# A change to a kernel

A Trainium2 kernel in raw Bass for eight cores. Each change is traced through the code before it is run; then its result is given, and at the end why.

## The inputs

From the reference program:

~~~python
D_MODEL = 1024
BATCH = 8
SEQ = 2048
DEPTH = 2
DEC_BATCH = 128
DEC_SEQ = 8
PAST_LEN = 16384
PAGE_SIZE = 128
MIX_WIDTH = D_MODEL
POOL_WIDTH = MIX_WIDTH // 2
CONV_WIDTH = MIX_WIDTH - POOL_WIDTH
POOL_WINDOWS = (2, 4, 8, 16)
N_POOL_GROUPS = len(POOL_WINDOWS)
POOL_GC = POOL_WIDTH // N_POOL_GROUPS
POOL_BUF = max(POOL_WINDOWS) - 1
CONV_K = 3
CONV_BUF = CONV_K - 1
N_CONV_HEADS = 8
D_FF = 4 * D_MODEL
PLE_DIM = 256
IN_COLS = POOL_WIDTH + 3 * CONV_WIDTH
EPS = 1e-6
kernel_name = "hybrid_pool_shortconv_decoder_step"
def setup_inputs(seed: int = 0) -> dict:
    key = jax.random.key(seed)
    ks = jax.random.split(key, 24)
    n = lambda k, s, sc=1.0: jax.random.normal(k, s, jnp.float32) * sc
    return {
        "x_prompt": n(ks[0], (BATCH, SEQ, D_MODEL)),
        "x_sample": n(ks[1], (DEC_BATCH, DEC_SEQ, D_MODEL)),
        "state_pool": n(ks[2], (DEPTH, DEC_BATCH, POOL_BUF, POOL_WIDTH)),
        "state_conv": n(ks[3], (DEPTH, DEC_BATCH, CONV_BUF, CONV_WIDTH)),
        "p_prompt": n(ks[4], (DEPTH, BATCH, SEQ, PLE_DIM)),
        "p_sample": n(ks[5], (DEPTH, DEC_BATCH, DEC_SEQ, PLE_DIM)),
        "norm_mix": 1.0 + n(ks[6], (DEPTH, D_MODEL), 0.05),
        "w_in": n(ks[7], (DEPTH, D_MODEL, IN_COLS), D_MODEL ** -0.5),
        "pool_w": n(ks[8], (DEPTH, N_POOL_GROUPS, POOL_GC, POOL_GC), POOL_GC ** -0.5),
        "pool_scale": 1.0 + n(ks[9], (DEPTH, POOL_WIDTH), 0.1),
        "conv_w": n(ks[10], (DEPTH, CONV_K, CONV_WIDTH), CONV_K ** -0.5),
        "conv_b": n(ks[11], (DEPTH, CONV_WIDTH), 0.02),
        "w_out": n(ks[12], (DEPTH, MIX_WIDTH, D_MODEL), MIX_WIDTH ** -0.5),
        "norm_mlp": 1.0 + n(ks[13], (DEPTH, D_MODEL), 0.05),
        "w_up": n(ks[14], (DEPTH, D_MODEL, D_FF), D_MODEL ** -0.5),
        "w_down": n(ks[15], (DEPTH, D_FF, D_MODEL), D_FF ** -0.5),
        "norm_ple": 1.0 + n(ks[16], (DEPTH, D_MODEL), 0.05),
        "w_ple_gate": n(ks[17], (DEPTH, D_MODEL, D_MODEL), D_MODEL ** -0.5),
        "w_ple_proj": n(ks[18], (DEPTH, PLE_DIM, D_MODEL), PLE_DIM ** -0.5),
        "norm_f": 1.0 + n(ks[19], (D_MODEL,), 0.05),
    }
~~~

## The kernel

This version passes the check below. Parts that the changes do not touch are left out, as marked.

~~~python
import numpy as np
from contextlib import ExitStack
import concourse.bass as bass
import concourse.mybir as mybir
from concourse.bass_utils import run_bass_kernel_spmd
F32 = mybir.dt.float32
BF16 = mybir.dt.bfloat16
AF = mybir.ActivationFunctionType
ALU = mybir.AluOpType
NCORES = 8
D = 1024
KT = 8
SEQ = 2048
NS = 128
NSEQ = 16
DSEQ = 8
DEPTH = 2
# ... lines 18 to 21 left out
CONV_BUF = 2
# ... lines 23 to 25 left out
TW = [512, 512, 512, 512, 128]
TOFF = [0, 512, 1024, 1536, 2048]
NTOK = SEQ + NS
NT = 5
SMP = 4
NSLOT = 9
# ... lines 32 to 47 left out
ADDED_TO = {1: (0, 0), 2: (0, 0), 6: (0, 1), 3: (0, 1), 4: (1, 0), 5: (1, 1), 7: (1, 1)}
COMPLETES = {2: (0, 0), 3: (0, 1), 4: (1, 0), 7: (1, 1)}
# ... lines 50 to 55 left out
    kind, l, q, p, two = group
# ... lines 57 to 62 left out
    kind, l, q, p, mp, i = key
# ... lines 64 to 68 left out
def sums_on_vector(group, j):
    ahead = neighbour(group, -1)
    return j == 3 if ahead is None else ahead[0] == "uprod"
def completing(kind, l, q, c, t):
    p, mp = t // 2, c // 2
    return (kind, l, q, p, mp, {v: i for i, v in COMPLETES.items()}[c % 2, t % 2])
def gate_order(l):
    alone = lambda t: [(c, t) for c in range(KT)]
    woven = []
# ... lines 78 to 83 stand in the diff
        order += [(0, k), (1, k)]
        if k >= 2:
            order += [(2, i) for i in (range(3) if k == 2 else [k])]
    return order + [(3, k) for k in range(KT)]
def on_pool(c, t):
    return t != SMP and c % 2 == 0
def first_square_on_vector(t, k):
    return k in {0: (1, 3, 5, 7), 1: (1, 5, 7)}.get(t, ())
# ... lines 92 to 94 left out
    return shared(nm) and k in ((1, 3, 5) if nm[2] == 2 else (1, 4, 6))
# ... lines 96 to 108 left out
BLOCKS = weight_blocks()
BLOCK_NO = {b: i for i, b in enumerate(BLOCKS)}
def block_of(key):
    kind, l = key[0], key[1]
# ... lines 113 to 115 left out
    if kind in ("up", "down"):
        return (kind, l, key[2] * 4 + key[3] // 2)
    if kind in ("uprod", "prod"):
# ... lines 119 to 126 left out
def bunched(nm):
    return nm in (("mix", 1, SMP), ("fin", DEPTH - 1, SMP))
class Plan:
    def __init__(self):
        self.now, self.later, self.n = 0.0, [], 0
        self.bank, self.prior, self.held = {}, {}, set()
        self.next_bank, self.occupant, self.open = 0, [None] * 8, set()
        self.closed, self.oldest = [0.0] * 8, False
        self.steps = {}
        self.at = None
        self.slot, self.loads, self.slot_user, self.free = {}, {}, [None] * NSLOT, [True] * NSLOT
        self.before_load = {}
        self.issued, self.limit = 4, 4
        self.sums, self.rooted, self.waiting = {}, {}, {}
        self.lay_out()
    def take_bank(self, key, hold=False):
        if self.oldest:
            self.next_bank = min((b for b in range(8) if b not in self.held and b not in self.open), key=lambda b: self.closed[b])
        while self.next_bank in self.held:
            self.next_bank = (self.next_bank + 1) % 8
        b = self.next_bank
        self.next_bank, self.closed[b] = (b + 1) % 8, self.now
        self.bank[key], self.prior[key], self.occupant[b] = b, self.occupant[b], key
        if hold:
            self.held.add(b)
        if key[0] in ("in", "out", "up", "down", "gate", "ple"):
            self.slot_user[self.slot[block_of(key)]] = key
        return b
    def more(self, limit=None):
# ... lines 156 to 179 left out
    def after(self, ahead, fn):
        self.n += 1
        self.later.append((self.now + ahead, self.n, fn))
# ... lines 183 to 191 left out
        self.now = to
# ... lines 193 to 198 left out
    def unit(self, key, t, n=KT):
        self.at = key
        self.advance(n * (TW[t] / 2400.0 + 0.0025))
    def follow(self, nm, k, wait, lag, pace, gap=1.5, then=None, head=None, slow=0.0, late=0.3, behind=None):
        t = nm[2]
        gathered = gathers(nm)
        def square():
            self.put("sq", nm, k)
            if bunched(nm):
                if k == KT - 1:
                    self.after(lag, lambda: stat(None))
            elif reduced(nm):
                if k == KT - 1:
# ... lines 212 to 218 stand in the diff
            if k == KT - 1:
                self.after(8.7 + slow, lambda: stat(None))
        def reduce():
            self.put("sum", nm)
            self.after(lag - 0.3, lambda: stat(None))
        def give_back(b):
            self.held.discard(b)
            self.closed[b] = self.now
        def applies(ahead):
            def one(i):
                self.put("apply", nm, i)
                if applied_on_pool(nm, i):
# ... lines 231 to 237 stand in the diff
                        self.put("store", t)
            for i in range(KT):
                self.after(ahead + i * pace, lambda i=i: one(i))
        def stat(k):
            if ("stat", nm) not in self.bank:
                self.take_bank(("stat", nm), hold=True)
            self.put("stat", nm, k)
            self.sums[nm] = self.sums.get(nm, 0) + 1
            if self.sums[nm] < (1 if gathered or reduced(nm) or bunched(nm) else KT):
                return
            if head:
                assert head not in self.rooted
                self.waiting.setdefault(head, []).append((nm, applies))
                return
            others = self.waiting.get(nm, [])
            self.rooted[nm] = [nm] + [o for o, _ in others]
            self.put("root", nm)
            if then:
                for _, other in others:
                    other(gap)
                applies(gap + (4.0 if others else 0.0))
            else:
# ... lines 260 to 266 stand in the diff
        for l in range(DEPTH):
            self.in_stage(l)
            self.out_stage(l)
            self.mlp_stage(l)
            self.gate_stage(l)
        self.at = "end"
# ... lines 273 to 294 left out
        self.at = ("first", "lead", 1)
# ... lines 296 to 300 left out
        self.at = ("first", "end", 1)
# ... lines 302 to 310 left out
        self.at = ("in", 0, "b", 1, 3)
# ... lines 312 to 350 left out
    def mlp_stage(self, l):
        keys = mlp_keys(l)
        last = {block_of(key): key for key in keys}
        self.oldest = True
        for k in range(KT):
# ... lines 356 to 362 stand in the diff
                self.take_bank(key)
                if key[:3] == ("down", l, 3):
                    self.follow(("ple", l, SMP), key[3], 2.0, 8.0, 5.0, gap=6.0, late=5.0)
            else:
                kind, _, q, p, mp, i = key
                chain = ({"uprod": "uchain", "prod": "chain"}[kind], l, q, p, mp, CHAIN[i])
                if i in (1, 5, 2):
                    self.open.add(self.take_bank(chain))
                self.slot_user[self.slot[block_of(key)]] = key
                if i in WEIGHT_SUM_OF:
                    self.slot_user[self.slot[("sum", l, mp % 2)]] = key
            self.at = key
            if not small:
                follower = neighbour(group_of(key), 1)
                if mp % 2 and i in WEIGHT_SUM_OF and follower and follower[3] == 0:
                    self.put("sums", follower, WEIGHT_SUM_OF[i])
                for j in tokens.get(key, ()):
                    for half in range(2):
                        self.put("tokens", "uprod", l, 0, 1, j, half)
# ... lines 382 to 387 stand in the diff
            if last[block_of(key)] == key:
                self.done_with(block_of(key))
            if key == ("down", l, 3, KT - 1, SMP):
                for k in range(KT):
                    self.follow(("ple", l, 0), k, 12.0 + 6.0 * k, 5.0, 5.0, gap=6.0, slow=3.0)
# ... lines 393 to 421 stand in the diff
class Signal:
    def __init__(self, nc, es, name, known, by=1):
        self.sem, self.name, self.by, self.n = es.enter_context(nc.semaphore(name)), name, by, 0
        self.known, self.seen = None if known is None else known[name], {}
    def up(self, key=None):
        self.n += self.by
        self.seen[key] = self.n
        return self.by
    def at(self, key):
        return 1 if self.known is None else self.known[key]
def program(known):
# ... lines 433 to 455 left out
    plan = PLAN
    bank, steps, loads = plan.bank, plan.steps, plan.loads
    es = ExitStack()
    with es:
        sb = lambda name, shape, dt: es.enter_context(nc.sbuf_tensor(name, shape, dt))
        h = [sb(f"h{t}", [128, KT, TW[t]], F32) for t in range(NT)]
        xn = [sb(f"xn{t}", [128, KT, TW[t]], BF16) for t in range(NT)]
        fm_all = sb("fm", [128, KT * NTOK], BF16)
        fm = [fm_all[:, KT * TOFF[t]:KT * (TOFF[t] + TW[t])].rearrange("p (k n) -> p k n", k=KT) for t in range(NT)]
        ring = sb("ring", [128, NSLOT, KT * 256], BF16)
        pE = sb("pE", [128, 2176], F32)
        pT = pE[:].bitcast(BF16).rearrange("p (k n) -> p k n", k=2)
# ... lines 468 to 482 left out
        ps = [es.enter_context(nc.psum_tensor(f"ps{i}", [128, 512], F32)) for i in range(8)]
        af = lambda off, n: arena[:, off:off + n]
        E_T = [pE[:, i * 528:(i + 1) * 528] for i in range(4)]
        T_T = [af(0, 528), af(528, 528)]
        CV_T = [af(1056, 516), af(1572, 516)]
        Z_T = af(2088, 512)
        in_pE, in_arena = pE[:].bitcast(BF16), arena[:].bitcast(BF16)
        spare = fm_all[:, KT * TOFF[2]:KT * TOFF[4]]
        TOKENS = {"uprod": {1: in_pE[:, 0:2048], 2: in_pE[:, 2048:4096], 4: in_arena[:, 0:2048]},
# ... lines 492 to 498 stand in the diff
        first_sq = [sqf[:, i, :].bitcast(BF16)[:, j * 512:j * 512 + 512] for j in range(2) for i in range(3)]
        first_sq += [fm[t][:, k, :] for t in (2, 3) for k in (2, 3)]
        made = []
        def signal(name, by=1):
            made.append(Signal(nc, es, name, known, by))
            return made[-1]
        full = signal("full")
        sq, root, cE, cCV, zf, part, relu, fsq, sig, fold, scaled = [signal(n) for n in ("sq", "root", "cE", "cCV", "zf", "part", "relu", "fsq", "sig", "fold", "scaled")]
        sqv, xnd, cvp, win, tap, hres, tsum, whole, fsv, wsv, prod, pws, summed = [signal(n) for n in ("sqv", "xnd", "cvp", "win", "tap", "hres", "tsum", "whole", "fsv", "wsv", "prod", "pws", "summed")]
        const, add, eh_in, eh_out, kE, kS, kCV, cvh, hpool, rooted, wsum = [signal(n) for n in ("const", "add", "eh_in", "eh_out", "kE", "kS", "kCV", "cvh", "hpool", "rooted", "wsum")]
# ... lines 509 to 513 left out
        vec_in, cvh_in, eh_load, pw_in, p_load = [signal(n, 16) for n in ("vec_in", "cvh_in", "eh_load", "pw_in", "p_load")]
# ... lines 515 to 524 left out
        def weight_sum(l, j, mp=None):
# ... lines 526 to 532 left out
        def weight_sum_last_used(e, group, j, mps):
            was = neighbour(group, -1)
            if was is None:
                e.wait_ge(full.sem, full.at(plan.before_load["sum", group[1], 0]))
                e.wait_ge(full.sem, full.at(plan.before_load["sum", group[1], 1]))
                return
            for mp in mps:
                e.wait_ge(full.sem, full.at(was[:4] + (was[4][mp % 2], {1: 5, 2: 6, 3: 7, 4: 3}[j])))
            if was[3] == 0:
                e.wait_ge(sum_out[j - 1].sem, sum_out[j - 1].at(was))
        def weight_sums(e, group, j):
            kind, l, q, p, two = group
            for mp in two:
# ... lines 546 to 548 left out
                square = lambda j: weight_sum(l, j, mp).rearrange("p (k n) -> p k n", k=4)
# ... lines 550 to 562 left out
                e.tensor_tensor(out=square(j), in0=a, in1=b, op=op).then_inc(done.sem, done.up(at))
# ... lines 564 to 568 left out
        def token_sum(j, kind, p, k, n=1):
# ... lines 570 to 572 left out
        def squared(l, q, c, t):
# ... lines 574 to 642 left out
        g_keys = [("gate", l, c, t) for l in range(DEPTH) for c, t in gate_order(l)]
        g_turns = {u: i for i, u in enumerate(g_keys)}
        p_keys = [u for u in g_keys if on_pool(u[2], u[3])]
        p_turns = {u: i for i, u in enumerate(p_keys)}
        last_in = lambda l: (l, 3, 3)
        def tensor_program(e):
            def bank_free(key):
                prior = plan.prior[key]
                if prior is not None and prior[0] != "warm":
                    s, at = read_by(prior)
                    e.wait_ge(s.sem, s.at(at))
            def weights_in(key, cc):
                blk = block_of(key)
                s = slot_in[plan.slot[blk]]
                e.wait_ge(s.sem, s.at(blk))
                if cc and BLOCK_NO[blk] < 4:
                    e.wait_ge(late_in[BLOCK_NO[blk]].sem, late_in[BLOCK_NO[blk]].at(blk))
            def product(key, cc, act, t, ready=None, n=KT):
                b, tw, blk = bank[key], TW[t], block_of(key)
                bank_free(key)
                for k in range(n):
                    if ready:
                        ready(k)
                    mm = e.matmul(ps[b][:, 0:tw], lhsT=wcol(blk, cc, k), rhs=act[t][:, k, :], start=k == 0, stop=k == n - 1)
# ... lines 667 to 671 left out
            def warm(i, n):
                key = ("warm", i)
                bank_free(key)
                for _ in range(n):
                    mm = e.matmul(ps[bank[key]][:, 0:128], lhsT=ones[:], rhs=ones[:], start=True, stop=True)
                mm.then_inc(full.sem, full.up(key))
            def sum_squares(nm, q, first, last, k=None):
                b, tw = bank[("stat", nm)], TW[nm[2]]
                mm = e.matmul(ps[b][:, 0:tw], lhsT=ones[:], rhs=q[:, 0:tw], start=first, stop=last)
                mm.then_inc(full.sem, full.up(("stat", nm, k)))
            def behind(key):
                for step in steps.get(key, ()):
                    if step[0] == "stat":
                        nm, k = step[1], step[2]
                        if k is None:
                            bank_free(("stat", nm))
                            if bunched(nm):
                                e.wait_ge(sq.sem, sq.at((nm, KT - 1)))
                                for i in range(KT):
                                    sum_squares(nm, sqs[:, i, :], i == 0, i == KT - 1, None if i == KT - 1 else i)
                                continue
                            if reduced(nm):
                                e.wait_ge(summed.sem, summed.at(nm))
                                sum_squares(nm, ssum, True, True)
                                continue
                            e.wait_ge(add.sem, add.at((nm, KT - 1)))
                            sum_squares(nm, sqa[:, gathered.index(nm) % 2, :], True, True)
                        else:
                            if k == 0:
                                bank_free(("stat", nm))
                            e.wait_ge(sq.sem, sq.at((nm, k)))
                            sum_squares(nm, sqs[:, k, :] if nm[2] == SMP else xn[0 if nm[0] == "fin" else nm[2]][:, k, :], k == 0, k == KT - 1, None if k == KT - 1 else k)
                    elif step[0] == "fold":
                        _, l, i, gp = step
                        blk = ("out", l, i)
                        s = slot_in[plan.slot[blk]]
                        bank_free(step)
                        if gp == 0:
                            e.wait_ge(s.sem, s.at(blk))
                            e.wait_ge(pws.sem, pws.at(l))
                        for gg in range(2):
                            g = 2 * gp + gg
                            mm = e.matmul(ps[bank[step]][:, gg * 256:gg * 256 + 256], lhsT=pwb[:, g, :],
                                          rhs=ring[:, plan.slot[blk], g * 256:g * 256 + 256], start=True, stop=True)
                        mm.then_inc(full.sem, full.up(step))
# ... lines 717 to 736 left out
            def lead(t, order):
                for i, k in order:
# ... lines 739 to 743 left out
                    if i == 0:
                        e.wait_ge(xnd.sem, xnd.at((("mix", 0, t), k)))
                    mm = e.matmul(ps[bank[key]][:, 0:512], lhsT=wcol(block_of(key), 0, k), rhs=xn[t][:, k, :], start=k == 0, stop=k == KT - 1)
                    if k == KT - 1:
                        mm.then_inc(full.sem, full.up(key))
            def share(key):
# ... lines 750 to 778 left out
                for k in range(4):
# ... lines 780 to 782 left out
                        w = weight_part(blk, 1 if i == 4 else 0, 0 if i == 1 else 1)[:, k, :]
                    if i in TOKEN_SUM_OF:
                        act = token_sum(TOKEN_SUM_OF[i], kind, p, k)
                    else:
# ... lines 787 to 792 stand in the diff
                first_sums(("mix", 0, 0), k, k + 2)
                warm(1 + k // 2, (8, 8, 8, 30)[k // 2])
            lead(0, arrival())
            in_unit(0, "u", 1, 0)
# ... lines 797 to 799 left out
            first_sums(("mix", 0, SMP), 0, KT)
# ... lines 801 to 815 left out
            for l in range(DEPTH):
# ... lines 817 to 837 left out
                for key in mlp_keys(l):
                    if key[0] in ("uprod", "prod"):
                        share(key)
                    else:
                        _, _, q, c, t = key
                        if c % 2 == 0:
                            weights_in(key, 0)
                        if key[0] == "down" and c == 0:
                            e.wait_ge(fsq.sem, fsq.at(("up", l, q, KT - 1, t)))
# ... lines 847 to 864 stand in the diff
            def take_root(nms):
                for nm in nms:
                    b, tw = bank[("stat", nm)], TW[nm[2]]
                    e.wait_ge(full.sem, full.at(("stat", nm, KT - 1 if nm[:2] == ("mix", 0) else None)))
                    e.activation(out=ps[b][:, 0:tw], in_=ps[b][:, 0:tw], func=AF.Ln, scale=1.0 / D, bias=EPS).then_inc(root.sem, root.up(("ln", nm)))
                for nm in nms:
                    b, tw = bank[("stat", nm)], TW[nm[2]]
                    e.wait_ge(root.sem, root.at(("ln", nm)))
                    if shared(nm):
                        if nm[2] == 3:
                            e.wait_ge(st_nps.sem, st_nps.at(DEPTH - 1))
                        e.activation(out=root_copy[nm[2]], in_=ps[b][:, 0:tw], func=AF.Exp, scale=-0.5).then_inc(root.sem, root.up(("copy", nm)))
                        e.wait_ge(root.sem, root.at(("copy", nm)))
                    e.activation(out=ps[b][:, 0:tw], in_=ps[b][:, 0:tw], func=AF.Exp, scale=-0.5).then_inc(root.sem, root.up(nm))
            def behind(key):
                for step in steps.get(key, ()):
                    if step[0] == "sq":
                        nm, k = step[1], step[2]
                        t = nm[2]
                        s, at = norm_input(nm, k)
                        e.wait_ge(s.sem, s.at(at))
                        if t == SMP:
                            e.activation(out=sqs[:, k, :], in_=h[t][:, k, :], func=AF.Square).then_inc(sq.sem, sq.up((nm, k)))
                            continue
                        if not gathers(nm):
                            if k == 0 and nm[0] == "fin":
                                e.wait_ge(full.sem, full.at(("gate", DEPTH - 1, KT - 1, 0)))
                            e.activation(out=xn[0 if nm[0] == "fin" else t][:, k, :], in_=h[t][:, k, :], func=AF.Square).then_inc(sq.sem, sq.up((nm, k)))
                            continue
                        freed = square_freed(nm, k)
                        if freed:
                            e.wait_ge(add.sem, add.at(freed))
                        e.activation(out=sqf[:, square_place(nm, k), :], in_=h[t][:, k, :], func=AF.Square).then_inc(sq.sem, sq.up((nm, k)))
                    elif step[0] == "root":
                        take_root(plan.rooted[step[1]])
                    elif step[0] == "scale":
                        nm, k = step[1], step[2]
                        y = yt[nm[2] % 2][:, k, :]
                        e.wait_ge(rooted.sem, rooted.at((nm, k)))
                        e.activation(out=y, in_=y, func=AF.Identity, scale=vcol(norm_column(nm) + k)).then_inc(scaled.sem, scaled.up((nm, k)))
                    elif step[0] == "fold":
                        _, l, i, gp = step
                        e.wait_ge(full.sem, full.at(step))
                        e.activation(out=ring[:, plan.slot[("out", l, i)], gp * 512:gp * 512 + 512], in_=ps[bank[step]][:], func=AF.Copy).then_inc(fold.sem, fold.up(step))
            def first_squares(nm, ks):
# ... lines 910 to 914 left out
                for k in ks:
                    e.wait_ge(x_part(t, k).sem, 16)
                    n = 8 * t + k
                    if n >= 10:
                        m = n - 10
                        e.wait_ge(full.sem, full.at(("stat", ("mix", 0, m // 8), m % 8)))
                    e.activation(out=first_sq[n % 10], in_=h[t][:, k, :], func=AF.Square).then_inc(sq.sem, sq.up((nm, k)))
            def copy_u(x):
                l, g, t = x
                b, tw = bank[("in", l, "u", g, t)], TW[t]
                e.wait_ge(full.sem, full.at(("in", l, "u", g, t)))
# ... lines 926 to 932 left out
                if t == SMP:
                    e.activation(out=e_tok(E_of(x))[:, :, POOL_BUF:ER], in_=rows(ps[b][:, 0:tw]), func=AF.Copy).then_inc(cE.sem, cE.up(x))
                else:
                    e.activation(out=E_of(x)[:, HE:HE + tw], in_=ps[b][:, 0:tw], func=AF.Copy).then_inc(cE.sem, cE.up(x))
            def copy_c(x):
                l, g, t = x
                b, tw = bank[("in", l, "c", g, t)], TW[t]
                e.wait_ge(full.sem, full.at(("in", l, "c", g, t)))
# ... lines 941 to 945 left out
                if x == (1, 0, 0):
                    e.wait_ge(prod.sem, prod.at((0, 7, 3)))
                    e.wait_ge(hpool.sem, hpool.at((0, 6, 3)))
                if t == SMP:
                    e.activation(out=cv_tok(CV_of(x))[:, :, CONV_BUF:CR], in_=rows(ps[b][:, 0:tw]), func=AF.Copy).then_inc(cCV.sem, cCV.up(x))
                else:
                    e.activation(out=CV_of(x)[:, CONV_BUF:CONV_BUF + tw], in_=ps[b][:, 0:tw], func=AF.Copy).then_inc(cCV.sem, cCV.up(x))
# ... lines 953 to 1002 left out
            for l in range(DEPTH):
# ... lines 1004 to 1017 left out
                def copy_part(key):
# ... lines 1019 to 1022 left out
                    if group:
                        _, _, wq, wp, two = group
                        dm, dt = COMPLETES[{1: 2, 5: 7, 6: 3}[i]]
# ... lines 1026 to 1034 left out
                    e.wait_ge(full.sem, full.at(key))
                    e.activation(out=PART[mp % 2][i], in_=ps[bank[("uchain", l, q, p, mp, CHAIN[i])]][:], func=AF.Copy).then_inc(part.sem, part.up(key))
                def relu_squared(q, p, two, i):
                    dm, dt = COMPLETES[i]
                    t = PAIRS[p][dt]
                    for mp in two:
                        key = ("uprod", l, q, p, mp, i)
                        if i == 4:
                            e.wait_ge(full.sem, full.at(key))
# ... lines 1044 to 1048 left out
                    for mp in two:
# ... lines 1050 to 1052 left out
                        e.activation(out=tokens_of("prod", p)[dt][:, 2 * mp + dm, :], in_=x, func=AF.Square).then_inc(fsq.sem, fsq.up(("up", l, q, 2 * mp + dm, t)))
                for key in mlp_keys(l):
# ... lines 1055 to 1062 left out
                    elif key[0] == "up":
                        _, _, q, c, t = key
                        x = ps[bank[key]][:, 0:TW[t]]
                        e.wait_ge(full.sem, full.at(key))
                        e.activation(out=x, in_=x, func=AF.Relu).then_inc(relu.sem, relu.up(key))
                        e.wait_ge(relu.sem, relu.at(key))
                        e.activation(out=fm[t][:, c, :], in_=x, func=AF.Square).then_inc(fsq.sem, fsq.up(key))
                    behind(key)
                for c, t in gate_order(l):
# ... lines 1072 to 1080 stand in the diff
                    behind(key)
            behind("end")
        def vector_program(e):
            def apply(nm, k):
                name, l, t = nm
                b, tw = bank[("stat", nm)], TW[t]
# ... lines 1087 to 1097 left out
            def behind(key):
                for step in steps.get(key, ()):
                    if step[0] == "apply" and not applied_on_pool(step[1], step[2]):
                        apply(step[1], step[2])
                    elif step[0] == "tokens":
                        token_sums(*step[1:])
                    elif step[0] == "sums" and sums_on_vector(step[1], step[2]):
                        weight_sums(e, *step[1:])
                    elif step[0] == "sum":
                        nm = step[1]
                        e.wait_ge(sq.sem, sq.at((nm, KT - 2)))
                        e.tensor_reduce(out=ssum7, in_=sqs[:, 0:KT - 1, :].rearrange("p k n -> p n k"), axis=mybir.AxisListType.X, op=ALU.add).then_inc(summed.sem, summed.up())
                        e.wait_ge(sq.sem, sq.at((nm, KT - 1)))
                        e.wait_ge(summed.sem, summed.n)
                        e.tensor_tensor(out=ssum[:], in0=ssum7, in1=sqs[:, KT - 1, :], op=ALU.add).then_inc(summed.sem, summed.up(nm))
# ... lines 1113 to 1135 left out
            def product_cv(x):
                l, g, t = x
                b, tw = bank[("in", l, "v", g, t)], TW[t]
                e.wait_ge(cCV.sem, cCV.at(x))
                e.wait_ge(full.sem, full.at(("in", l, "v", g, t)))
                if t == SMP:
                    c3 = cv_tok(CV_of(x))[:, :, CONV_BUF:CR]
                    e.tensor_tensor(out=c3, in0=c3, in1=rows(ps[b][:, 0:tw]), op=ALU.mult).then_inc(cvp.sem, cvp.up(x))
                else:
                    c2 = CV_of(x)[:, CONV_BUF:CONV_BUF + tw]
                    e.tensor_tensor(out=c2, in0=c2, in1=ps[b][:, 0:tw], op=ALU.mult).then_inc(cvp.sem, cvp.up(x))
            def windows(x):
                l, g, t = x
                tw, w = TW[t], 2 << g
# ... lines 1150 to 1165 left out
                if t == SMP or g == 1:
# ... lines 1167 to 1169 left out
                    for i in range(g + 1):
# ... lines 1171 to 1173 left out
                        e.tensor_tensor(out=T[:, v:n], in0=src[:, v:n], in1=src[:, v - sh:n - sh], op=ALU.add).then_inc(win.sem, win.up())
                        src = T
                else:
# ... lines 1177 to 1180 left out
                    e.tensor_tensor_scan(out=src[:, HE:n], data0=E[:, HE:n], data1=E[:, HE - w:n - w], initial=carryS[:, g:g + 1] if t else 0.0,
                                         op0=ALU.add, op1=ALU.subtract).then_inc(win.sem, win.up(("scan",) + x))
# ... lines 1183 to 1191 left out
            def rest_of_conv(x):
# ... lines 1193 to 1204 left out
                if t == SMP:
                    e.tensor_tensor(out=rows(fm[t][:, 4 + g, :]), in0=cv_tok(Z_T)[:, :, 0:DSEQ], in1=rows(ps[b][:, 0:TW[t]]), op=ALU.mult).then_inc(tap.sem, tap.up(("y",) + x))
                else:
                    e.tensor_tensor(out=fm[t][:, 4 + g, :], in0=Z_T[:, 0:TW[t]], in1=ps[b][:, 0:TW[t]], op=ALU.mult).then_inc(tap.sem, tap.up(("y",) + x))
# ... lines 1209 to 1216 left out
            def first_square(t, k):
                n = 8 * t + k
                e.wait_ge(x_part(t, k).sem, 16)
                if n >= 10:
                    m = n - 10
                    e.wait_ge(full.sem, full.at(("stat", ("mix", 0, m // 8), m % 8)))
                e.tensor_tensor(out=first_sq[n % 10], in0=h[t][:, k, :], in1=h[t][:, k, :], op=ALU.mult).then_inc(sqv.sem, sqv.up((("mix", 0, t), k)))
# ... lines 1224 to 1255 left out
            for l in range(DEPTH):
# ... lines 1257 to 1268 left out
                def residual(key, c, t):
                    e.wait_ge(full.sem, full.at(key))
                    e.tensor_tensor(out=h[t][:, c, :], in0=h[t][:, c, :], in1=ps[bank[key]][:, 0:TW[t]], op=ALU.add).then_inc(hres.sem, hres.up(key))
# ... lines 1272 to 1274 left out
                def whole_part(key):
# ... lines 1276 to 1278 left out
                    e.wait_ge(full.sem, full.at(key))
                    e.tensor_tensor(out=x, in0=x, in1=ps[bank[("uchain", l, q, p, mp, CHAIN[i])]][:], op=ALU.add).then_inc(whole.sem, whole.up(key))
# ... lines 1281 to 1284 left out
                    e.scalar_tensor_tensor(out=fm[0][:, 2 * mp, :], in0=x, scalar=0.0, in1=x, op0=ALU.max, op1=ALU.mult).then_inc(fsv.sem, fsv.up(("up", l, q, 2 * mp, t)))
                def add_product(key):
                    _, _, q, p, mp, i = key
                    dm, dt = ADDED_TO[i]
# ... lines 1289 to 1291 left out
                    e.wait_ge(full.sem, full.at(key))
                    e.tensor_tensor(out=x, in0=x, in1=ps[bank[("chain", l, q, p, mp, CHAIN[i])]][:], op=ALU.add).then_inc(hres.sem, hres.up(key))
                if l + 1 < DEPTH:
                    scale_pool_w(l + 1, Z_T)
                for key in mlp_keys(l):
# ... lines 1297 to 1311 left out
                    else:
# ... lines 1313 to 1315 left out
                        elif i not in (3, 2):
                            add_product(key)
                            if (mp, i) in ((1, 5), (0, 6)):
                                token_sums("prod", l, q, p, 3, 0 if i == 5 else 1)
                            elif i == 7:
                                token_sums("prod", l, q, p, 4, mp)
                        elif (mp, i) == (1, 2):
                            for late in (3, 2):
# ... lines 1324 to 1333 stand in the diff
                        i = p_turns[key]
                        if i >= 2:
                            e.wait_ge(hpool.sem, hpool.at(p_keys[i - 2][1:]))
                        e.tensor_tensor(out=TMP_T[i % 2][:, 0:tw], in0=G, in1=ps[b2][:, 0:tw], op=ALU.mult).then_inc(prod.sem, prod.up((l, c, t)))
                    else:
# ... lines 1339 to 1345 stand in the diff
                kind, l, i = blk
                s = plan.slot[blk]
                user = plan.before_load[blk]
                if user:
                    e.wait_ge(full.sem, full.at(user))
                if kind == "in":
                    dst, src = ring[:, s, :].rearrange("p (c n) -> p c n", c=2), w_in[l, i].rearrange("c p n -> p c n")
# ... lines 1353 to 1356 left out
            def behind(key):
                for step in steps.get(key, ()):
                    if step[0] == "add" and step[2]:
                        nm, k = step[1], step[2]
                        n = gathered.index(nm)
                        acc = sqf[:, square_place(nm, 0), :]
                        e.wait_ge(sq.sem, sq.at((nm, k)))
                        if k > 1:
                            e.wait_ge(add.sem, add.at((nm, k - 1)))
                        out = acc
                        if k == KT - 1:
                            out = sqa[:, n % 2, :]
                            if n >= 2:
                                e.wait_ge(full.sem, full.at(("stat", gathered[n - 2], None)))
                        e.tensor_tensor(out=out, in0=acc, in1=sqf[:, square_place(nm, k), :], op=ALU.add).then_inc(add.sem, add.up((nm, k)))
                    elif step[0] == "apply" and applied_on_pool(step[1], step[2]):
                        nm, k = step[1], step[2]
                        t = nm[2]
                        s = st_y[2 * (t % 2) + k // 4]
                        e.wait_ge(root.sem, root.at(("copy", nm)))
                        e.wait_ge(s.sem, s.at(stored_before[t]))
                        e.tensor_tensor(out=yt[t % 2][:, k, :], in0=h[t][:, k, :], in1=root_copy[t], op=ALU.mult).then_inc(rooted.sem, rooted.up((nm, k)))
                    elif step[0] == "sums":
                        if not sums_on_vector(step[1], step[2]):
                            weight_sums(e, *step[1:])
                for blk in loads.get(key, ()):
                    load(blk)
            def head_u(x):
# ... lines 1385 to 1388 left out
                if l == 1 and u_at[x] - u_at[(1, 0, 0)] < 4:
                    e.wait_ge(full.sem, full.at(("ple", 0, 7, 3)))
# ... lines 1391 to 1399 left out
            def tail_u(x):
# ... lines 1401 to 1408 left out
                e.tensor_copy(out=carryE[:, g, :], in_=E_of(x)[:, TW[t]:TW[t] + HE]).then_inc(kE.sem, kE.up(x))
            def head_cv(x):
# ... lines 1411 to 1414 left out
                if x == (1, 0, 0):
                    e.wait_ge(prod.sem, prod.at((0, 7, 3)))
                    e.wait_ge(hpool.sem, hpool.at((0, 6, 3)))
# ... lines 1418 to 1426 left out
            def tail_cv(x):
# ... lines 1428 to 1435 left out
                e.tensor_copy(out=carryCV[:, g, :], in_=CV_of(x)[:, TW[t]:TW[t] + CONV_BUF]).then_inc(kCV.sem, kCV.up(x))
            def keep_sum(x):
                l, g, t = x
                if g >= 2 and t < 3:
# ... lines 1440 to 1442 left out
                    e.tensor_copy(out=carryS[:, g:g + 1], in_=T_T[g % 2][:, HE + TW[t] - 1:HE + TW[t]]).then_inc(kS.sem, kS.up(x))
# ... lines 1444 to 1453 left out
            for cc in range(2):
                for i in range(4):
# ... lines 1456 to 1458 left out
                    e.dma_start(out=ring[:, i, o], in_=w_in[l, n, cc]).then_inc(s.sem, s.up(BLOCKS[i]))
# ... lines 1460 to 1467 left out
            for l in range(DEPTH):
# ... lines 1469 to 1482 left out
                for c, t in by_tile():
                    behind(("out", l, c, t))
                for key in mlp_keys(l):
                    behind(key)
# ... lines 1487 to 1498 stand in the diff
                src = x_s if t == SMP else x_p[t]
                n = KT // len(x_in[t])
                for i, s in enumerate(x_in[t]):
                    e.dma_start(out=h[t][:, i * n:i * n + n, :], in_=src[:, i * n:i * n + n, :]).then_inc(s.sem, s.up(0))
            def store_y(t):
                i, nm = t % 2, ("fin", DEPTH - 1, t)
                n = 2 if shared(nm) else 4
                dst = y_s if t == SMP else y_p[t]
                for lo in range(0, KT, n):
# ... lines 1508 to 1513 left out
                    e.dma_start(out=dst[:, lo:lo + n, :], in_=yt[i][:, lo:lo + n, 0:TW[t]]).then_inc(s.sem, s.up(t))
            def behind(key):
                for step in steps.get(key, ()):
                    if step[0] == "store":
                        store_y(step[1])
# ... lines 1519 to 1528 left out
            for l in range(DEPTH):
# ... lines 1530 to 1551 left out
                if l + 1 < DEPTH:
                    e.wait_ge(full.sem, full.at(("prod", l, 3, 1, 3, 4)))
# ... lines 1554 to 1580 left out
def kernel(x_prompt, x_sample, state_pool, state_conv, p_prompt, p_sample,
# ... lines 1582 to 1592 left out
    def blocks(w):
        w = f(w)
        l, kk, n = w.shape
# ... lines 1596 to 1625 left out
~~~

## The check

Each version is built for the chip and then run in the instruction-level simulator with its race detector on. The run must end, and the outputs must be finite and agree with the reference within bounds. A version can fail by a data race, a semaphore race, a deadlock, NaN or inf, wrong values, a read of memory that it has not written, or a refusal by the build. The simulator fills memory that was never written with NaN and refuses most reads of bytes that still belong to an earlier tile. The race detector takes semaphore waits and drains, with what follows from them, as order. Queue order serves between TensorE's matmuls and transposes, except in the row-tile case below; on another engine it does not order a compute instruction's write after an earlier compute instruction's read, whatever the distance. It also counts as data races, when nothing orders them, two engines on one PSUM bank and 32-partition quadrant, reads included; two matmuls from different row tiles of one tiling mode into one bank and quadrant; and two Pool instructions in which different Q7 cores both read or both write the same 16 partitions, the cores being counted from each operand's start partition. A wait on an engine's compute instruction covers its earlier compute instructions. Most reads of SBUF or PSUM bytes last written under another tensor's name are refused, padding included.

## Change 1, to the kernel above

~~~diff
--- before.py
+++ after.py
@@ -78,6 +78,11 @@
     for c in range(4):
         woven += [(c, 1), (2 * c, SMP), (2 * c + 1, SMP)]
     return alone(0) + woven + alone(1)[4:] + alone(2) + alone(3)
+def short_products(l):
+    order = gate_order(l)
+    n = len(order)
+    at = [i + 2 if i <= n - 6 else i + 1 if i <= n - 4 else i for i in range(n)]
+    return {key: [order[i] for i in range(n) if at[i] == j] for j, key in enumerate(order)}
 def arrival():
     order = []
     for k in range(KT):
@@ -212,7 +217,7 @@
                     self.after(late, reduce)
             elif gathered:
                 self.after(0.3, add)
-            else:
+            elif lag is not None:
                 self.after(lag, lambda: stat(k))
         def add():
             self.put("add", nm, k)
@@ -231,7 +236,7 @@
                     self.after(4.5 if t == 3 else 2.5, lambda: self.put("scale", nm, i))
                 if i == KT - 1:
                     b = self.bank[("stat", nm)]
-                    self.after(9.0, lambda: give_back(b))
+                    self.after(3.0 if self.oldest else 9.0, lambda: give_back(b))
                     if behind:
                         behind()
                     if then:
@@ -260,7 +265,11 @@
                 applies(gap)
                 for _, other in others:
                     other(gap + KT * pace)
-        self.after(wait, square)
+        if wait is None:
+            square()
+        else:
+            self.after(wait, square)
+        return stat
     def lay_out(self):
         for i in range(4):
             self.slot[BLOCKS[i]], self.free[i] = i, False
@@ -356,7 +365,7 @@
             self.follow(("mlp", l, 2), k, 2.0 + 3.2 * k, 5.0, 3.2, gap=20.0, slow=3.0)
             self.follow(("mlp", l, 3), k, 57.6 + 3.2 * k, 5.0, 3.2, gap=20.0, slow=3.0)
         tokens = {("prod", l, 3, 0, 3, 3): (1,), ("uprod", l, 0, 1, 0, 1): (2,), ("uprod", l, 0, 1, 1, 1): (3,), ("uprod", l, 0, 1, 0, 5): (4,)}
-        self.limit = BLOCK_NO["gate", l, 0]
+        self.limit, direct = BLOCK_NO["gate", l, 0], {}
         for key in keys:
             small = key[0] in ("up", "down")
             if small:
@@ -382,6 +391,13 @@
                 if key == ("prod", l, 3, 1, 3, 1):
                     self.more(len(BLOCKS))
             self.unit(key, SMP if small else 0, KT if small else 4)
+            if not small and kind == "prod" and p == 1 and i in COMPLETES:
+                dm, dt = COMPLETES[i]
+                direct[2 + dt] = self.follow(("ple", l, 2 + dt), 2 * mp + dm, None, None, 2.0, gap=22.0 if dt else 6.0)
+            if key == keys[-1]:
+                for t in (3, 2):
+                    for k in range(KT):
+                        direct[t](k)
             if not small and i in (4, 3, 2):
                 self.open.discard(self.bank[chain])
                 self.closed[self.bank[chain]] = self.now
@@ -393,29 +409,29 @@
                     self.follow(("ple", l, 1), k, 66.0 + 6.0 * k, 5.0, 5.0, gap=6.0, slow=3.0)
         self.done_with(("sum", l, 0), ("sum", l, 1))
         self.oldest = False
-        for k in range(KT):
-            self.follow(("ple", l, 2), k, 0.5 + 1.4 * k, 5.0, 2.0)
-            self.follow(("ple", l, 3), k, 16.0 + 2.2 * k, 5.0, 1.5)
     def gate_stage(self, l):
-        last = l == DEPTH - 1
+        short, self.oldest = short_products(l), True
         for c, t in gate_order(l):
-            joined = ("fin" if last else "mix", l if last else l + 1, 1) if t == SMP else None
-            nm = ("fin", l, t) if last else ("mix", l + 1, t)
             self.take_bank(("gate", l, c, t))
-            self.take_bank(("ple", l, c, t))
-            if last:
-                later = t == 3 and on_pool(c, t)
-                pace = {SMP: 0.5, 1: 1.1, 2: 1.3, 3: 0.6}.get(t, 2.0)
-                self.follow(nm, c, 4.4 if later else 3.0, 3.5 if t == 3 else 4.5, pace, gap=1.0 if t == 3 else 1.5, then="store", head=joined)
-            else:
-                pace = 0.9 if t == SMP else 2.4 if t == 3 else 2.0
-                self.follow(nm, c, 3.0, 4.5, pace, gap=10.0 if t == 3 else 1.5, head=joined,
-                            slow=3.0 if t == 3 else 0.0)
+            for key in short[c, t]:
+                self.take_bank(("ple", l) + key)
             self.unit(("gate", l, c, t), t, 10)
+            for key in short[c, t]:
+                self.gated(l, *key)
             if c % 2 and t == 3:
                 self.done_with(("gate", l, c // 2))
                 if c == KT - 1:
                     self.done_with(("ple", l, 0))
+        self.oldest = False
+    def gated(self, l, c, t):
+        wait = 2.2 if on_pool(c, t) else 0.8
+        if l == DEPTH - 1:
+            pace = {SMP: 0.5, 1: 1.1, 2: 1.3, 3: 0.6}.get(t, 2.0)
+            self.follow(("fin", l, t), c, wait, 3.5 if t == 3 else 4.5, pace, gap=1.0 if t == 3 else 1.5, then="store", head=("fin", l, 1) if t == SMP else None)
+        else:
+            pace = 0.9 if t == SMP else 2.4 if t == 3 else 2.0
+            self.follow(("mix", l + 1, t), c, wait, 4.5, pace, gap=10.0 if t == 3 else 1.5, head=("mix", l + 1, 1) if t == SMP else None,
+                        slow={2: 5.0, 3: 3.0}.get(t, 0.0))
 PLAN = Plan()
 def norm_column(nm):
     return {"mix": V_NMIX + nm[1] * 8, "mlp": V_NMLP + nm[1] * 8, "ple": V_NPLE + nm[1] * 8, "fin": V_NF}[nm[0]]
@@ -492,7 +508,7 @@
                   "prod": {1: spare[:, 0:2048], 2: spare[:, 2048:4096], 4: spare[:, 4096:6144]}}
         PART = [{1: af(1024, 512), 5: af(1536, 512), 6: spare[:, 6144:7168].bitcast(F32)},
                 {1: spare[:, 7168:8192].bitcast(F32), 5: EH[:].rearrange("p a b -> p (a b)")[:, 0:512], 6: af(2048, 512)}]
-        G_T = [af(0, 512), af(512, 512)]
+        G_T = [af(0, 512), af(512, 512), fm_all[:, KT * TOFF[SMP]:KT * NTOK].bitcast(F32)]
         TMP_T = [af(1024, 512), af(1536, 512)]
         yt = [fm_all[:, i * 8192:(i + 1) * 8192].bitcast(F32).rearrange("p (k n) -> p k n", k=KT) for i in range(2)]
         stage = fm_all[:, KT * TOFF[3] + 6 * 512:KT * TOFF[3] + 8 * 512].bitcast(F32)
@@ -787,6 +803,16 @@
                         act = {1: lo[:, k, :], 2: lo[:, 4 + k, :], 3: hi[:, 4 + k, :]}[i]
                     mm = e.matmul(ps[b][:], lhsT=w, rhs=act, start=first and k == 0, stop=k == 3, skip_group_check=True)
                 mm.then_inc(full.sem, full.up(key))
+            def short(l, c, t):
+                key = ("ple", l, c, t)
+                bank_free(key)
+                if (c, t) == (0, 0):
+                    weights_in(key, 0)
+                    e.wait_ge(p_load.sem, p_load.at(l))
+                for kk in range(2):
+                    mm = e.matmul(ps[bank[key]][:, 0:TW[t]], lhsT=ring[:, plan.slot[("ple", l, 0)], kk * D + c * 128:kk * D + c * 128 + 128],
+                                  rhs=pT[:, kk, TOFF[t]:TOFF[t] + TW[t]], start=kk == 0, stop=kk == 1)
+                mm.then_inc(full.sem, full.up(key))
             e.wait_ge(const.sem, const.at("ones"))
             warm(0, 56)
             for k in range(0, KT, 2):
@@ -847,18 +873,12 @@
                         product(key, c % 2, xn if key[0] == "up" else fm, t, normed(("mlp", l, t)) if key[:4] == ("up", l, 0, 0) else None)
                     behind(key)
                 for c, t in gate_order(l):
-                    key, key2 = ("gate", l, c, t), ("ple", l, c, t)
+                    key = ("gate", l, c, t)
                     if t in (0, SMP) and c % 2 == 0:
                         weights_in(key, 0)
                     product(key, c % 2, xn, t, normed(("ple", l, t)) if c == 0 else None)
-                    bank_free(key2)
-                    if (c, t) == (0, 0):
-                        weights_in(key2, 0)
-                        e.wait_ge(p_load.sem, p_load.at(l))
-                    for kk in range(2):
-                        mm = e.matmul(ps[bank[key2]][:, 0:TW[t]], lhsT=ring[:, plan.slot[("ple", l, 0)], kk * D + c * 128:kk * D + c * 128 + 128],
-                                      rhs=pT[:, kk, TOFF[t]:TOFF[t] + TW[t]], start=kk == 0, stop=kk == 1)
-                    mm.then_inc(full.sem, full.up(key2))
+                    for c2, t2 in short_products(l)[c, t]:
+                        short(l, c2, t2)
                     behind(key)
             behind("end")
         def scalar_program(e):
@@ -1072,9 +1092,9 @@
                     key = ("gate", l, c, t)
                     b, tw, i = bank[key], TW[t], g_turns[key]
                     e.wait_ge(full.sem, full.at(key))
-                    if i >= 2:
-                        e.wait_ge(prod.sem, prod.at(g_keys[i - 2][1:]))
-                    e.activation(out=G_T[i % 2][:, 0:tw], in_=ps[b][:, 0:tw], func=AF.Sigmoid).then_inc(sig.sem, sig.up(key))
+                    if i >= 3:
+                        e.wait_ge(prod.sem, prod.at(g_keys[i - 3][1:]))
+                    e.activation(out=G_T[i % 3][:, 0:tw], in_=ps[b][:, 0:tw], func=AF.Sigmoid).then_inc(sig.sem, sig.up(key))
                     if key == g_keys[-1]:
                         e.wait_ge(st_nps.sem, st_nps.at(DEPTH - 1))
                         e.activation(out=root_copy[3][:, 0:1], in_=invcnt[:, 0:1], func=AF.Ln).then_inc(root.sem, root.up("tables"))
@@ -1324,10 +1344,10 @@
                                 add_product(key[:4] + (0, late))
                                 add_product(key[:4] + (1, late))
                         behind(key)
-                for c, t in gate_order(l):
+                def gated(c, t):
                     key = ("gate", l, c, t)
                     tw, b2 = TW[t], bank[("ple", l, c, t)]
-                    G = G_T[g_turns[key] % 2][:, 0:tw]
+                    G = G_T[g_turns[key] % 3][:, 0:tw]
                     e.wait_ge(sig.sem, sig.at(key))
                     e.wait_ge(full.sem, full.at(("ple", l, c, t)))
                     if on_pool(c, t):
@@ -1339,7 +1359,10 @@
                         e.tensor_tensor(out=ps[b2][:, 0:tw], in0=G, in1=ps[b2][:, 0:tw], op=ALU.mult).then_inc(prod.sem, prod.up((l, c, t)))
                         e.wait_ge(prod.sem, prod.n)
                         e.tensor_tensor(out=h[t][:, c, :], in0=h[t][:, c, :], in1=ps[b2][:, 0:tw], op=ALU.add).then_inc(hres.sem, hres.up(key))
-                    behind(key)
+                for key in gate_order(l):
+                    for c, t in short_products(l)[key]:
+                        gated(c, t)
+                    behind(("gate", l) + key)
             behind("end")
         def gpsimd_program(e):
             def load(blk):
@@ -1487,12 +1510,12 @@
                     if key == ("uprod", l, 3, 1, 3, 6):
                         e.wait_ge(full.sem, full.at(key))
                         e.dma_start(out=pT, in_=p_in[l]).then_inc(p_load.sem, p_load.up(l))
-                for c, t in gate_order(l):
-                    key = ("gate", l, c, t)
-                    if on_pool(c, t):
-                        e.wait_ge(prod.sem, prod.at((l, c, t)))
-                        e.tensor_tensor(out=h[t][:, c, :], in0=h[t][:, c, :], in1=TMP_T[p_turns[key] % 2][:, 0:TW[t]], op=ALU.add).then_inc(hpool.sem, hpool.up((l, c, t)))
-                    behind(key)
+                for key in gate_order(l):
+                    for c, t in short_products(l)[key]:
+                        if on_pool(c, t):
+                            e.wait_ge(prod.sem, prod.at((l, c, t)))
+                            e.tensor_tensor(out=h[t][:, c, :], in0=h[t][:, c, :], in1=TMP_T[p_turns["gate", l, c, t] % 2][:, 0:TW[t]], op=ALU.add).then_inc(hpool.sem, hpool.up((l, c, t)))
+                    behind(("gate", l) + key)
             behind("end")
         def sync_program(e):
             def load_x(t):
~~~

### Trace

1. The hunks, in order.
 - `short_products(l)`: delays each "ple" product behind later gate products.
 - `follow`: `lag is not None` guards the stat; `wait is None` calls `square()` at once; `stat` is returned. `give_back` comes after 3.0 when `oldest` is set.
 - `mlp_stage`: new `direct` dict; squares for ("ple", l, 2) and ("ple", l, 3) are placed behind "prod" keys, stats at the last key. The old loops after the stage go.
 - `gate_stage` and `gated`: banks follow the shifted order, `oldest` is on.
 - `G_T` gains a third buffer in `fm_all` at `KT * TOFF[SMP]`.
 - Tensor: `short`. Scalar: three sigmoid buffers. Vector and Pool: residuals follow `short_products`.

2. Does `short_products` keep the order and lose nothing? n = 8 + 12 + 4 + 8 + 8 = 40. Entries 0..34 go to 2..36, 35 to 36, 36 to 37, and 37, 38, 39 stay. Steps 0 and 1 are empty, step 2 has entry 0, step 20 has 18, step 36 has 34 and 35, step 37 has 36 and 37, step 39 has 39. All 40 appear once, in monotone order. The guard `(c, t) == (0, 0)` in `short` is still the first ple product, and ("ple", 0, 7, 3) is still the last, so `full.at(("ple", 0, 7, 3))` in `head_u` keeps its meaning.

3. Do the sigmoids deadlock with the later products? Sigmoid i waits `prod.at(g_keys[i - 3][1:])`. Entry i-3 has its ple product at step i-1 at the latest, before gate i on TensorE. Vector's `gated(i-3)` needs `sig` of i-3, already done. For i = 39, entry 36 sits at step 37. Banks aside, no cycle forms here.

4. Is `G_T[2]` safe? It spans elements 16384 to 17408 of `fm_all`, 1024 bf16 = 512 fp32, exactly `fm[SMP]`; `yt` ends at 16384. The first write is sigmoid i = 2, after `full.at(key)` of that gate product; the wait covers earlier TensorE instructions, so the "down" SMP reads are done. In layer 0 the last use is i = 38, (6, 3), read by Vector. Entry 39, (7, 3), is odd, so Vector runs `e.wait_ge(prod.sem, prod.n)`, which orders that read before Vector's later writes to `fm[SMP]`. The operand is SBUF fp32, legal for both engines. The definition of `root_copy` is left out, so an overlap with it cannot be checked.

5. Pool and `TMP_T`: Vector waits `hpool.at(p_keys[i - 2][1:])` before reusing a half, and Pool waits `prod.at((l, c, t))`. Both walk one list, so the turn numbers agree.

6. Now the new condition in `mlp_stage`: `if not small and kind == "prod" and p == 1 and i in COMPLETES`. Which keys meet it? Keys unpack as `kind, _, q, p, mp, i`. The test names p but not q. Is q always 3 when p is 1? The `tokens` table maps ("uprod", l, 0, 1, 0, 1), a key with q = 0 and p = 1, and ("prod", l, 3, 0, 3, 3) triggers token sums for ("uprod", l, 0, 1). So p is the outer loop, and p = 1 starts again at q = 0.

7. Do "prod" keys exist for q = 0, 1, 2 with p = 1? `fm[t]` holds KT = 8 blocks of 128, or 1024 features, while `D_FF` is 4096; `block_of` uses `key[2] * 4 + key[3] // 2`. Four quarters are needed, and `add_product` adds each into x with `hres.up(key)`, key carrying q. Hence each (t, k) with t in 2, 3 meets the condition at q = 0, 1, 2 and 3.

8. By hand: at ("prod", l, 0, 1, 0, 2), `COMPLETES[2]` = (0, 0), so `follow(("ple", l, 2), 0, None, None, 2.0, gap=6.0)`. `wait is None`, so `square()` runs now and does `self.put("sq", nm, 0)` with `self.at` equal to that q = 0 key, set by `unit`. With i = 7 and mp = 3, `COMPLETES[7]` = (1, 1) gives ("ple", l, 3), k = 7. The same puts recur at q = 1, 2, 3. The body of `put` is left out; nothing printed shows a caller that drops repeats, and the `steps` lists are iterated plainly.

9. Does a stat count close it? `direct[t](k)` runs once for each k at `keys[-1]`, with `sums` reaching KT = 8. That fixes the stats, not the extra square steps; `direct[2 + dt]` is merely overwritten.

10. What does Scalar do at the q = 0 key? Its mlp loop ends each turn in `behind(key)`. For "sq" it runs `s, at = norm_input(nm, k)`, then `e.wait_ge(s.sem, s.at(at))`. `norm_input` gets only nm and k, so all four copies wait for one value. Its body is left out, but that value is likely the last addition to `h[t][:, k, :]`: before the change, the single square sat after the whole stage and passed the race detector. So the copy at q = 0 waits for the q = 3 addition.

11. Can q = 3 be reached without Scalar? Vector's q = 3 `add_product` waits `full.at(key)` of ("prod", l, 3, 1, ...). TensorE needs the activations of that quarter, most of them written by `relu_squared` on Scalar, for example `fsq.up(("up", l, q, 2 * mp + dm, t))`. Scalar's loop must pass the remaining q = 0 keys and q = 1, 2, 3 for that, but it stands at the wait. Every "prod" chain is read by Vector, not Scalar, so TensorE may run somewhat ahead, yet it cannot obtain the next quarter's relu squares. The circle is Scalar on `hres`, Vector on `full`, TensorE on `fsq`.

12. Does a run-ahead escape exist, such as Scalar having issued all relu work beforehand? `relu_squared` itself waits `full.at(("uprod", ..., i))` of its own quarter and is issued per key in the same loop, with `fm` reused by every quarter. So it cannot precede the q = 0 square by three quarters.

13. Had the wait been passable, the square would still write `xn[t][:, k, :]`, which is the mlp input that "uprod" reads at q = 1, 2, 3. That would give races or wrong values, but it lies behind the wait and is not reached.

14. Ranking: the hang is met in layer 0, in the p = 1 half, on any schedule, and precedes the gate stage and its buffers. The overwriting of `xn` is second and masked. Forecast: the run stops with Scalar waiting for an addition that needs Scalar's own later work.

Verdict before the run: it deadlocks (chance of passing: 5 in 100).

### Result

The version deadlocked.

~~~text
DeadlockException: Deadlock detected!
simulate(): machine quiescent with 5 timeline(s) still parked — deadlock:
  Core 0: ACT waits for DVE, DVE waits for ACT.
  Core 0: ACT is stuck at I-11558 (EventSemaphore, just before kernel.py:912): hres (Sem117) is 212 and must be >= 277. DVE I-15743 (TensorTensor, kernel.py:1313) would add 1, but comes 62 instructions after I-15681, where DVE is stuck; 427 more instructions would add to it.
  Core 0: DVE is stuck at I-15681 (EventSemaphore, just before kernel.py:1300): part (Sem106) is 60 and must be >= 65. ACT I-11601 (Activation, kernel.py:1056) would add 1, but comes 43 instructions after I-11558, where ACT is stuck; 131 more instructions would add to it.
  Core 0: PL is stuck at I-19391 (EventSemaphore, just before kernel.py:1394): sq (Sem101) is 79 and must be >= 87. ACT I-11559 (Activation, kernel.py:912) would add 1, but comes 1 instruction after I-11558, where ACT is stuck; 283 more instructions would add to it.
  Core 0: PE is stuck at I-3780 (EventSemaphore, just before kernel.py:804): part (Sem106) is 60 and must be >= 61. ACT I-11601 (Activation, kernel.py:1056) would add 1, but comes 43 instructions after I-11558, where ACT is stuck; 131 more instructions would add to it.
  Core 0: SP is stuck at I-20873 (EventSemaphore, just before kernel.py:1574): full (Sem100) is 527 and must be >= 528. PE I-3785 (Matmult, kernel.py:804) would add 1, but comes 5 instructions after I-3780, where PE is stuck; 1036 more instructions would add to it.
~~~

## Trying a fix

Steps 7, 10 and 11 found this fault: the condition lacks q. ACT waits at I-11558 for hres 277 with 212 reached; DVE (65) and PE (61) wait for part at 60, which ACT's I-11601 would raise. The repair is to place each square only in quarter q = 3.

~~~diff
--- before.py
+++ after.py
@@ -392,5 +392,5 @@
                     self.more(len(BLOCKS))
             self.unit(key, SMP if small else 0, KT if small else 4)
-            if not small and kind == "prod" and p == 1 and i in COMPLETES:
+            if not small and kind == "prod" and (q, p) == (3, 1) and i in COMPLETES:
                 dm, dt = COMPLETES[i]
                 direct[2 + dt] = self.follow(("ple", l, 2 + dt), 2 * mp + dm, None, None, 2.0, gap=22.0 if dt else 6.0)
~~~

With q fixed at 3, each square of tiles 2 and 3 is placed once, behind the product that completes its block, and no later quarter needs xn. The main risk is that Vector defers the additions for i = 3 and 2 to (mp, i) = (1, 2): Scalar may wait there while a root or square that others need stands behind it. The bank order of the gate stage and the third sigmoid buffer are also untested. The patch probably passes. Chance of passing: 72 in 100.

The patched version deadlocked.

~~~text
DeadlockException: Deadlock detected!
simulate(): machine quiescent with 5 timeline(s) still parked — deadlock:
  Core 0: PL waits for an instruction of its own.
  Core 0: PL is stuck at I-19316 (EventSemaphore, just before kernel.py:1394): add (Sem126) is 47 and must be >= 49. PL I-19318 (TensorTensor, kernel.py:1394) would add 1, but comes 2 instructions after this wait, on the same engine; 85 more instructions would add to it.
  Core 0: DVE is stuck at I-15986 (EventSemaphore, just before kernel.py:1359): sig (Sem109) is 13 and must be >= 14. ACT I-11983 (Activation, kernel.py:1097) would add 1, but comes 4 instructions after I-11979, where ACT is stuck; 66 more instructions would add to it.
[cut]
~~~

### A second try, on top of the first

The first fault is gone; another that it hid shows. PL waits for add 49 with 47 reached, and its own I-19318 would make only 48: an add waits for its predecessor, which is issued after it. Seven adds per gathered norm make 47 likely six norms and five adds of ("mix", 1, 0), so k = 7 precedes k = 6. Call T the start of the unit after (0, 1). (6, 0) is gated at T and squared at T + 2.2; (7, 0) is gated after the short (0, SMP) unit, at T + 0.56, and squared at T + 1.36. The line `wait = 2.2 if on_pool(c, t) else 0.8` reverses them. Pairs sharing a step, (2, 3) with (3, 3) and (4, 3) with (5, 3), swap likewise. One wait for all keeps the call order; 2.2 leaves Pool's residuals their distance.

~~~diff
--- before.py
+++ after.py
@@ -425,5 +425,5 @@
         self.oldest = False
     def gated(self, l, c, t):
-        wait = 2.2 if on_pool(c, t) else 0.8
+        wait = 2.2
         if l == DEPTH - 1:
             pace = {SMP: 0.5, 1: 1.1, 2: 1.3, 3: 0.6}.get(t, 2.0)
~~~

Calls of `gated` come in gate order, and `after` breaks ties by its counter, so with one wait each tile's squares and adds are placed with k ascending and every add finds its predecessor issued. The odd and SMP squares only move later, which cannot make their inputs late. The message was cut, and the rest of layer 0's gates with their stat banks and the layer 1 tail have not run yet, so a third fault remains possible. Chance of passing: 66 in 100.

The patched version passed the check.

The version with both patches passed; it was not run on a chip. Both faults are cured: each direct square is placed once, at q = 3, and squares keep the order of the `gated` calls. The second patch gives up the earlier place of the odd and SMP squares, more than reordering the crossed pairs needed. The split of 47 into norms rested on left-out lines. The swaps at tile 3 had not been reached in a run.

## Why change 1 failed

A wait placed ahead of work that its own increment depends on never ends. The code and both messages give that rule. Before the change the loops after the stage placed each square once, past all quarters, and in the gate stage the waits kept each tile's squares in ascending k. Planned times that differ by parity need a check after every short unit or shared step. A chip would hang on either fault; the Trainium skill's page on debugging hangs lists unsatisfiable semaphore waits.

The trace in hindsight. Steps 6 to 10 decided the first deadlock: the missing `q`, the four copies, and the one value all wait for.

Step 1 says too much in "delays each "ple" product": by step 2's own count, entries 37 to 39 stay where they are.

Step 11 is false in "Scalar on `hres`, Vector on `full`, TensorE on `fsq`": the message has both Vector and TensorE on `part`.

Step 12 is too wide in "`relu_squared` itself waits `full.at(("uprod", ..., i))`": the printed wait stands under `if i == 4:`.

Steps 8, 10 and 12 leaned on the unprinted `put`, `norm_input` and the call of `relu_squared`. The results bear out the first two: the copies were kept, and the wait lay beyond q = 0.

The second deadlock is absent from the trace. Step 2 shows the order of entries to be monotone, but no step adds the waits of `gated`, 2.2 and 0.8, to the times at which it is called. Step 14 therefore ranks only the `xn` overwrite as a second fault. That overwrite was not reached; the patched version does not have it, since its squares come only at q = 3.

To carry over. When work is hung on a loop's keys by a condition, check that the condition names every loop index over which the work would repeat, here `q` as well as `p`. Otherwise an early trip can wait for a sum that only a later trip completes, with the waiting engine feeding those trips. When a delay depends on the item, add it to the time of each call: calls in order do not give events in order.
